# A change to a kernel

A Trainium2 kernel in Tile. Each change is traced through the code before it is run; then its result is given, and at the end why.

## The inputs

From the reference program:

~~~python
D_MODEL = 1024
BATCH = 1
SEQ = 256
DEPTH = 2
HEAD_DIM = 64
D_MIX = D_MODEL
POOL_WIDTH = D_MIX // 4
POOL_WINDOWS = (2, 4, 8, 16)
POOL_GROUP = POOL_WIDTH // len(POOL_WINDOWS)
MOBA_WIDTH = D_MIX // 4
MOBA_HEADS = MOBA_WIDTH // HEAD_DIM
MOBA_BLOCK = 256
MOBA_TOPK = 3
MOBA_QCHUNK = 32
DIL_WIDTH = D_MIX // 4
DIL_HEADS = DIL_WIDTH // HEAD_DIM
DILATIONS = ((128, 1), (512, 4), (2048, 16))
CONV_WIDTH = D_MIX - POOL_WIDTH - MOBA_WIDTH - DIL_WIDTH
CONV_KERNEL = 31
ROPE_THETA = 500000.0
ROPE_DIMS = HEAD_DIM // 4
D_FF = 2816
RMS_EPS = 1e-6
LN_EPS = 1e-5
NEG_INF = -1e30
OFF_POOL = 0
OFF_MOBA = OFF_POOL + POOL_WIDTH
OFF_DIL = OFF_MOBA + 3 * MOBA_WIDTH
OFF_CONV = OFF_DIL + 3 * DIL_WIDTH
D_IN = OFF_CONV + 2 * CONV_WIDTH
GRID_W = 64
CTX_LEN = 256
EPS = 1e-6
NEG_INF_2 = -1e30
MIX_WIDTH = D_MODEL
A_GROUPS = 4
A_CHUNK = 128
A_WIDTH = MIX_WIDTH // 2
A_GDIM = A_WIDTH // A_GROUPS
B_HEADS = 8
B_WIDTH = MIX_WIDTH - A_WIDTH
B_HDIM = B_WIDTH // B_HEADS
def setup_inputs(seed=0):
    out = dict(first_inputs(seed))
    for name, value in second_inputs(seed + 1).items():
        if name != "x":
            out[name + "_2"] = value
    return out
def setup_inputs(seed=0):
    import zlib
    import numpy as np
    out = dict(_drawn_inputs(seed))
    spreads = {}
    factors = {'conv_b': 6.396,
     'conv_ln_b': 8.0,
     'a_b_s_2': 3.235,
     'a_v_g_2': 5.624,
     'b_rpb_2': 6.343,
     'c_q_g_2': 8.0,
     'c_k_g_2': 8.0,
     'conv_b_2': 5.417}
    for name, (base, spread) in spreads.items():
        noise = np.random.default_rng([zlib.crc32(name.encode()), seed]).standard_normal(out[name].shape)
        drawn = base * np.exp(spread * noise) if base else spread * noise
        out[name] = __import__('jax').numpy.asarray(drawn.astype(out[name].dtype))
    for name, factor in factors.items():
        out[name] = (out[name] * factor).astype(out[name].dtype)
    return out
~~~

## The kernel

This version passes the check below. Parts that the changes do not touch are left out, as marked.

~~~python
import math
from contextlib import ExitStack
import numpy as np
import concourse.bass as bass
import concourse.tile as tile
from concourse import mybir
F32 = mybir.dt.float32
F32R = mybir.dt.float32r
I32 = mybir.dt.int32
AF = mybir.ActivationFunctionType
ALU = mybir.AluOpType
AX = mybir.AxisListType
PSUM = bass.MemoryType.PSUM
NOSYNC = mybir.DependencyInfo(mybir.DependencyClass.NoSync, mybir.DependencyReason.DATA)
D, DFF, S = 1024, 2816, 256
KD, KF = D // 128, DFF // 128
# ... lines 17 to 20 left out
def _const_tables():
    col = {}
    parts = []
    def put(name, arr):
        arr = np.asarray(arr, np.float32).reshape(128, -1)
        o = sum(p.shape[1] for p in parts)
        col[name] = (o, o + arr.shape[1])
        parts.append(arr)
    put("ident", np.eye(128))
# ... lines 30 to 36 left out
    w = np.stack([np.repeat(wnd[j], 64) for j in range(2)], axis=1).astype(np.float64)
# ... lines 38 to 47 left out
    return np.ascontiguousarray(np.concatenate(parts, axis=1)), col
# ... lines 49 to 55 left out
def _cols(v):
    v = np.asarray(v)
    return np.ascontiguousarray(v.reshape(-1, 128).T)
# ... lines 59 to 64 left out
def _layout(inputs):
    x = {n: np.asarray(v) for n, v in inputs.items()}
    a = {n: x[n] for n in _PLAIN}
    a["x"] = x["x"].reshape(S, D)
    a["ctx_2"] = x["ctx_2"].reshape(S, D)
    a["pos"] = x["positions"].reshape(2, 128).T
    for f in ("ffn1", "ffn2"):
        for n in ("gate", "up"):
            a[f"{f}_{n}"] = np.stack([_fm(w, 0, DFF) for w in x[f"{f}_{n}"]])
        a[f"{f}_down"] = np.stack([_tm(w, 0, D) for w in x[f"{f}_down"]])
    a["w_in_fm"] = np.stack([np.concatenate([_fm(w, 1792, 2304), _fm(w, 0, 256)]) for w in x["w_in"]])
    a["w_in_tm"] = np.stack([_tm(w, 256, 1792) for w in x["w_in"]])
    a["w_out"] = x["w_out"].reshape(2, 4, 2, 128, D).transpose(0, 1, 3, 2, 4)
# ... lines 78 to 80 left out
    a["w_out_ab"] = _tm(x["w_out_ab_2"][0], 0, D)
    a["w_qkv"] = _tm(x["w_qkv_c_2"][0], 0, 1536)
    a["w_out_c"] = _tm(x["w_out_c_2"][0], 0, D)
    a["w_up"] = np.stack([_fm(w, 0, 2 * DFF) for w in x["w_up_2"]])
    a["w_down"] = np.stack([_tm(w, 0, D) for w in x["w_down_2"]])
    col, parts = {}, []
    def put(name, arr):
        o = sum(p.shape[1] for p in parts)
        col[name] = (o, o + arr.shape[1])
        parts.append(arr)
    for n in ("ffn1_norm", "mix_norm", "ffn2_norm", "pool_scale", "conv_w", "conv_b", "conv_ln_g",
              "conv_ln_b", "a_v_g_2", "conv_w_2", "conv_b_2", "norm_g_2", "c_2", "c_ctx_2", "b_ada_2"):
# ... lines 93 to 100 left out
    return {n: np.ascontiguousarray(v) for n, v in a.items()}, col, ccol
_PLAIN = ["final_norm", "w_ada_2", "b_ada_2", "norm_g_2", "a_b_s_2", "c_q_g_2", "c_k_g_2"]
def build(tc, a, out, col, ccol, stop=99):
    nc = tc.nc
    V, A, P, T = nc.vector, nc.scalar, nc.gpsimd, nc.tensor
    with ExitStack() as ctx:
        _build(ctx, tc, nc, V, A, P, T, a, out, col, ccol, stop)
def _build(ctx, tc, nc, V, A, P, T, a, out, col, ccol, stop):
    def pool(name, bufs, space=None, stack=None, side=None):
        kw = dict(space=space) if space is not None else {}
        if side is not None:
            kw["side"] = side
        return (stack or ctx).enter_context(tc.tile_pool(name=name, bufs=bufs, reuse_waits="tile", **kw))
    const = pool("const", 1)
# ... lines 115 to 119 left out
    cst = const.tile([128, a["consts"].shape[1]], F32, name="cst")
    nc.sync.dma_start(cst, a["consts"])
    par = const.tile([128, a["params"].shape[1]], F32, name="par")
    nc.sync.dma_start(par, a["params"])
    def C(name):
        lo, hi = ccol[name]
        return cst[:, lo:hi]
    def pcol(name, i):
        lo, _ = col[name]
        return par[:, lo + i:lo + i + 1]
    ident = C("ident")
    def load_w(src, split=2):
        _, k, n = src.shape
        raw = wraw.tile([128, 2048], F32, name="raw")[:, :k * n].rearrange("p (k n) -> p k n", n=n)
        nc.sync.dma_start(raw, src)
        hi = whi.tile([128, 2048], F32R, name="hi")[:, :k * n].rearrange("p (k n) -> p k n", n=n)
        lo = wlo.tile([128, 2048], F32R, name="lo")[:, :k * n].rearrange("p (k n) -> p k n", n=n)
        step = -(-k // split)
        for k0 in range(0, k, step):
            s = slice(k0, min(k, k0 + step))
            A.activation(hi[:, s], raw[:, s], AF.Copy)
            V.tensor_tensor(lo[:, s], raw[:, s], hi[:, s].bitcast(F32), op=ALU.subtract)
        return hi, lo
    def mm3(ps, l, r, li, ri, start, stop):
        lh, ll = l[0][li], l[1][li]
        rh, rl = r[0][ri], r[1][ri]
        f = T.matmul(ps, lh, rh, start=start, stop=False, skip_group_check=True)
        T.matmul(ps, lh, rl, start=False, stop=False, skip_group_check=True)
        e = T.matmul(ps, ll, rh, start=False, stop=stop, skip_group_check=True)
# ... lines 149 to 151 left out
    def split(hi, lo, src, scale=None):
        A.activation(hi, src, AF.Copy)
        V.tensor_tensor(lo, src, hi.bitcast(F32), op=ALU.subtract)
    def rsqrt(v, n, root=1.0):
        y, t, w, z = (small.tile([128, n], F32, name=f"rs{i}", tag=f"rs{i}_{n}") for i in range(4))
        V.tensor_scalar(y.bitcast(I32), v.bitcast(I32), -0.5, float(0x5F3759DF), op0=ALU.mult, op1=ALU.add)
        V.tensor_tensor(t, y, y, op=ALU.mult)
        V.tensor_scalar(z, y, 0.375, None, op0=ALU.mult)
        V.tensor_tensor(t, t, v, op=ALU.mult)
        V.scalar_tensor_tensor(w, t, 10.0 / 3.0, t, op0=ALU.subtract, op1=ALU.mult)
        V.scalar_tensor_tensor(y, w, 5.0, z, op0=ALU.add, op1=ALU.mult)
        V.tensor_tensor(t, y, y, op=ALU.mult)
        V.tensor_scalar(z, y, -0.5 * root, None, op0=ALU.mult)
        V.tensor_tensor(t, t, v, op=ALU.mult)
        V.scalar_tensor_tensor(w, t, 3.0, z, op0=ALU.subtract, op1=ALU.mult)
        return w
    def rstd(ssum, n, count, eps):
        v = small.tile([128, n], F32, name="rv", tag=f"rv{n}")
        V.tensor_scalar(v, ssum, count * eps, None, op0=ALU.add)
        return rsqrt(v, n, math.sqrt(count))
    xs = res.tile([128, 2, D], F32, name="xs")
# ... lines 173 to 181 left out
    def rms_cols(ss, t0, nt):
        v = small.tile([128, nt], F32, name="ssv", tag=f"ssv{nt}")
        V.scalar_tensor_tensor(v, ss[:, t0:t0 + nt, 0], D * 1e-6, ss[:, t0:t0 + nt, 1],
                               op0=ALU.add, op1=ALU.add)
        return rsqrt(v, nt, math.sqrt(D))
    def prenorm1(gname, l, work, tp):
        ss = sumsq((0, 1), work)
        for k in range(0, KD, 2):
            ps = tp.tile([128, 2, 256], F32, name="xtp", tag="tp")
            for kk in range(2):
                for tt in range(2):
                    T.transpose(ps[:, kk, tt * 128:(tt + 1) * 128],
                                xs[:, tt, (k + kk) * 128:(k + kk + 1) * 128], ident)
            for kk in range(2):
                g = pcol(gname, l * KD + k + kk)
                hi, lo = xT[0][:, k + kk, :256], xT[1][:, k + kk, :256]
                A.activation(hi, ps[:, kk], AF.Copy, scale=g)
                V.scalar_tensor_tensor(lo, ps[:, kk], g, hi.bitcast(F32),
# ... lines 200 to 202 left out
        for tt in range(2):
            T.matmul(pr[:, tt * 128:(tt + 1) * 128], r[:, tt:tt + 1].to_broadcast([128, 128]), ident,
# ... lines 205 to 208 left out
    def fm_pair(mm, w, mcols, n, name):
        ps = mm.tile([128, 2, n], F32, name=name, tag="mm")
        last = None
        for j in range(2):
            for k in range(KD):
                f, e = mm3(ps[:, j], w, xT, (slice(None), k, slice(j * 128, (j + 1) * 128)),
                           (slice(None), k, slice(0, n)), k == 0, k == KD - 1)
# ... lines 216 to 218 left out
        return ps
    def ffn1(gname, wg, wu, wd, l):
        with ExitStack() as st:
            work = pool("fwork", 2, stack=st, side="right")
# ... lines 223 to 228 stand in the diff
            hT = [hp.tile([128, KF, 256], F32R, name=n) for n in ("hTh", "hTl")]
            for m in range(0, KF, 2):
                cg = load_w(wg[m // 2])
                cu = load_w(wu[m // 2])
                pg = fm_pair(mm, cg, m, 256, "pg")
                pu = fm_pair(mm, cu, m, 256, "pu")
                g = work.tile([128, 2, 256], F32, name="g")
                V.tensor_tensor(g, pg, rb[:, None, :].to_broadcast([128, 2, 256]), op=ALU.mult)
                A.activation(g, g, AF.Silu)
# ... lines 238 to 243 stand in the diff
                    k1 = min(KF, k0 + 4)
                    cd = load_w(wd[half][:, k0:k1])
                    for k in range(k0, k1):
# ... lines 247 to 255 stand in the diff
            pi = w.tile([128, 2], I32, name="pi")
            nc.sync.dma_start(pi, a["pos"])
            pf = w.tile([128, 2], F32, name="pf")
            V.tensor_copy(pf, pi)
# ... lines 260 to 264 left out
            V.tensor_scalar(kk, ang, 1.0 / TWO_PI, big, op0=ALU.mult, op1=ALU.add)
# ... lines 266 to 272 left out
            for c in left:
                V.scalar_tensor_tensor(ang, kk, -c, ang, op0=ALU.mult, op1=ALU.add)
            V.tensor_scalar(ang, ang, math.pi, -math.pi, op0=ALU.min, op1=ALU.max)
            sn = const.tile([128, 2, 8], F32, name="sn")
            A.activation(sn, ang, AF.Sin)
            V.scalar_tensor_tensor(ang, ang, -1.0, ang, op0=ALU.mult, op1=ALU.max)
            V.tensor_scalar(ang, ang, -1.0, math.pi / 2, op0=ALU.mult, op1=ALU.add)
            cs = const.tile([128, 2, 8], F32, name="cs")
            A.activation(cs, ang, AF.Sin)
        return cs, sn
    def bc_mid(ap, n):
        return ap[:, None, :].to_broadcast([128, n, ap.shape[-1]])
    def mixer1(l):
        w_fm, w_tm, w_out = a["w_in_fm"][l], a["w_in_tm"][l], a["w_out"][l]
        with ExitStack() as st:
            work = pool("mwork", 2, stack=st)
            keep = pool("mkeep", 1, stack=st)
            mm = pool("mmm", 4, PSUM, st)
            tp = pool("mtp", 3, PSUM, st)
            r, rb = prenorm1("mix_norm", l, work, tp)
            rb2 = rb[:, None, :].to_broadcast([128, 2, 256])
            mixT = [keep.tile([128, KD, 256], F32R, name=n) for n in ("mixh", "mixl")]
# ... lines 295 to 304 left out
            P.memset(hc[:, :, 0:30], 0.0)
            V.scalar_tensor_tensor(hc[:, :, 30:], gg, 1.0, ga, op0=ALU.add, op1=ALU.mult)
            yc = keep.tile([128, 2, 256], F32, name="yc")
            yp = keep.tile([128, 256], F32, name="yp")
            def tap(eng, dst, j, t, first):
# ... lines 310 to 312 left out
                else:
                    eng.scalar_tensor_tensor(dst, hc[:, j, t:t + 256], w, dst, op0=ALU.mult, op1=ALU.add)
            for t in range(NPOOL):
# ... lines 316 to 318 left out
                if t:
                    P.tensor_tensor(yp, yp, pr, op=ALU.add)
            todo = [(0, t) for t in range(31)] + [(1, t) for t in range(NPOOL, 31)]
            def taps(n):
                for _ in range(min(n, len(todo))):
# ... lines 324 to 330 stand in the diff
                    t1, t2 = v8[:, :, 0:8], v8[:, :, 8:16]
                    cb, sb = bc_mid(cs[:, tt], 8), bc_mid(sn[:, tt], 8)
                    rt = [work.tile([128, 8, 8], F32, name=f"rt{i}") for i in range(4)]
                    P.tensor_tensor(rt[0], t1, cb, op=ALU.mult)
                    P.tensor_tensor(rt[1], t2, sb, op=ALU.mult)
                    P.tensor_tensor(rt[2], t2, cb, op=ALU.mult)
                    P.tensor_tensor(rt[3], t1, sb, op=ALU.mult)
                    P.tensor_tensor(t1, rt[0], rt[1], op=ALU.subtract)
                    P.tensor_tensor(t2, rt[2], rt[3], op=ALU.add)
                    ps = tp.tile([128, 4, 128], F32, name="pqk", tag="tp")
                    for b in range(4):
                        T.transpose(ps[:, b], qkv[:, tt, qo + b * 128:qo + (b + 1) * 128], ident)
# ... lines 343 to 347 left out
                for grp in range(4):
                    qt, par = grp // 2, grp % 2
                    nk = 128 + 128 * qt
                    hs = slice(64 * par, 64 * par + 64)
                    ps = tp.tile([128, 2, nk], F32, name="ps", tag="tp")
                    for i in range(2):
                        T.matmul(ps[:, i], qkT[hs, i, qt * 128:qt * 128 + 128], qkT[hs, 2 + i, 0:nk],
                                 start=True, stop=True)
                    e = (e0, e1)[qt][:, 2 * par:2 * par + 2]
                    mk = mask[:, 0:128] if qt == 0 else mask[:, 128:384]
                    mc = slice(2 * grp, 2 * grp + 2)
                    V.scalar_tensor_tensor(e, ps, SCALE, bc_mid(mk, 2), op0=ALU.mult, op1=ALU.add)
                    V.reduce_max(mx[:, mc], e, axis=AX.X, negate=True)
                    for i in range(2):
                        c = mc.start + i
                        A.activation(e[:, i], e[:, i], AF.Exp, bias=mx[:, c:c + 1],
# ... lines 364 to 370 stand in the diff
                    ps = tp.tile([128, 4, 128], F32, name="ppt", tag="tp")
                    for h in range(4):
                        T.transpose(ps[:, h], src[:, h, ko:ko + 128], ident)
                    A.activation(dst, ps, AF.Copy)
                for j in range(2):
                    ps = tp.tile([128, 256], F32, name="pyv", tag="tp")
                    for s in range(2):
                        h, c = 2 * j + s, 2 * s + j
                        hs = slice(64 * s, 64 * s + 64)
                        T.matmul(ps[hs], qkv[:, 0, vo + h * 64:vo + h * 64 + 64], pt0[:, c], start=True,
                                 stop=False, skip_group_check=True)
                        T.matmul(ps[hs, 128:256], qkv[:, 1, vo + h * 64:vo + h * 64 + 64], pt1[:, c],
                                 start=False, stop=True, skip_group_check=True)
                    split(mixT[0][:, m0 + j], mixT[1][:, m0 + j], ps)
            qkv = keep.tile([128, 2, 1536], F32, name="qkv")
            for n in range(3):
                pq = [mm.tile([128, 512], F32, name="pq", tag="mm") for _ in range(2)]
                for k0 in (0, 4):
                    cw = load_w(w_tm[n][:, k0:k0 + 4])
                    for k in range(k0, k0 + 4):
                        for tt in range(2):
                            mm3(pq[tt], xT, cw, (slice(None), k, slice(tt * 128, tt * 128 + 128)),
                                (slice(None), k - k0), k == 0, k == KD - 1)
# ... lines 394 to 402 left out
            P.memset(up[:, :, 0:16], 0.0)
            V.tensor_tensor(up[:, :, 16:], pp, rb2, op=ALU.mult)
            s2 = work.tile([128, 2, 272], F32, name="s2", bufs=1)
            P.tensor_tensor(s2[:, :, 1:], up[:, :, 1:], up[:, :, :-1], op=ALU.add)
            s4 = work.tile([128, 2, 272], F32, name="s4", bufs=1)
            P.tensor_tensor(s4[:, :, 3:], s2[:, :, 3:], s2[:, :, 1:-2], op=ALU.add)
            s8 = work.tile([128, 272], F32, name="s8", bufs=1)
            P.tensor_tensor(s8[:, 7:], s4[:, 1, 7:], s4[:, 1, 3:-4], op=ALU.add)
            s16 = work.tile([128, 272], F32, name="s16", bufs=1)
            P.tensor_tensor(s16[:, 15:], s8[:, 15:], s8[:, 7:-8], op=ALU.add)
# ... lines 413 to 415 left out
            for j in range(2):
                for s in range(2):
                    hs = slice(64 * s, 64 * s + 64)
                    sv = sums[j][s]
                    e = work.tile([128, 16], F32, name="pe16")
                    P.tensor_tensor(e[hs], sv[:, 16:32], rc[hs, j], op=ALU.mult)
                    P.tensor_tensor(pl[hs, j, 0:16], e[hs], up[hs, j, 16:32], op=ALU.subtract)
                    V.scalar_tensor_tensor(pl[hs, j, 16:], sv[:, 32:], rw[hs, j:j + 1], up[hs, j, 32:],
                                           op0=ALU.mult, op1=ALU.subtract)
            for j in range(2):
                ps = tp.tile([128, 256], F32, name="pps", tag="tp")
                for s in range(2):
                    hs = slice(64 * s, 64 * s + 64)
                    T.matmul(ps[hs], poolw[hs, l, j, :], pl[hs, j, :], start=True, stop=True)
# ... lines 430 to 435 left out
            if NPOOL:
                V.tensor_tensor(yc[:, 1], yc[:, 1], yp, op=ALU.add)
            for j in range(2):
                A.activation(yc[:, j], yc[:, j], AF.Identity, scale=0.5, bias=pcol("conv_b", l * 2 + j))
            pm = tp.tile([128, 256], F32, name="pm", tag="tp")
            for j in range(2):
                T.matmul(pm, ones256, yc[:, j], start=j == 0, stop=j == 1)
# ... lines 443 to 447 left out
            for tt in range(2):
                for j in range(2):
                    T.matmul(pv[:, tt:tt + 1], sq[:, j, tt * 128:tt * 128 + 128], ones256[:, 0:1],
                             start=j == 0 and tt == 0, stop=j == 1, skip_group_check=True)
            rl = rstd(pv, 2, 1.0, 1e-5)
            prl = tp.tile([128, 256], F32, name="prl", tag="tp")
            for tt in range(2):
                T.matmul(prl[:, tt * 128:(tt + 1) * 128], rl[:, tt:tt + 1].to_broadcast([128, 128]),
                         ident, start=True, stop=True)
            for j in range(2):
                V.tensor_tensor(yc[:, j], yc[:, j], prl, op=ALU.mult)
                A.activation(yc[:, j], yc[:, j], AF.Identity, scale=pcol("conv_ln_g", l * 2 + j),
                             bias=pcol("conv_ln_b", l * 2 + j))
            th = work.tile([128, 2, 256], F32, name="th", tag="sq", bufs=1)
            A.activation(th, yc, AF.Tanh, scale=0.5)
            V.scalar_tensor_tensor(yc, th, 1.0, yc, op0=ALU.add, op1=ALU.mult)
# ... lines 464 to 466 left out
            po = [[mm.tile([128, 512], F32, name="po", tag="mm") for _ in range(2)] for _ in range(2)]
            order = (0, 6, 2, 4)
            for k0 in order:
                cw = load_w(w_out[k0 // 2])
                for k in (k0, k0 + 1):
                    for tt in range(2):
                        for half in range(2):
                            mm3(po[tt][half], mixT, cw, (slice(None), k, slice(tt * 128, tt * 128 + 128)),
                                (slice(None), k - k0, slice(half * 512, half * 512 + 512)),
                                k == order[0], k == order[-1] + 1)
            for half in range(2):
# ... lines 478 to 536 stand in the diff
    cs, sn = rope_tables()
    ones256 = const.tile([128, 128], F32, name="ones256")
    P.memset(ones256, 1.0 / 256)
    poolw = const.tile([128, 2, 2, 64], F32, name="poolw")
    nc.sync.dma_start(poolw, a["pool_w"])
    done = 0
    for l in range(2):
        for f in (lambda: ffn1("ffn1_norm", a["ffn1_gate"][l], a["ffn1_up"][l], a["ffn1_down"][l], l),
                  lambda: mixer1(l),
                  lambda: ffn1("ffn2_norm", a["ffn2_gate"][l], a["ffn2_up"][l], a["ffn2_down"][l], l)):
# ... lines 547 to 555 stand in the diff
        r = rms_cols(ss, 0, 2)
        for h in range(2):
            hs = slice(512 * h, 512 * h + 512)
            gB = work.tile([128, 512], F32, name="gB", tag="xv")
            nc.sync.dma_start(gB, row_bc(a["final_norm"][hs]))
            for tt in range(2):
                V.scalar_tensor_tensor(xs[:, tt, hs], xs[:, tt, hs], r[:, tt:tt + 1], gB,
                                       op0=ALU.mult, op1=ALU.mult)
    if stop <= 7:
# ... lines 565 to 571 stand in the diff
    nc.sync.dma_start(xc, a["ctx_2"].rearrange("(t p) d -> p t d", p=128))
    xT = [b2.tile([128, KD, 512], F32R, name=n) for n in ("xTh2", "xTl2")]
    def X(tt):
        return xs[:, tt] if tt < 2 else xc[:, tt - 2]
    def scale_cols(modc, v, l, gi):
        t = small.tile([128, KD, 2], F32, name="acol")
        lo = col["norm_g_2"][0] + (l * 4 + gi) * KD
        V.scalar_tensor_tensor(t, modc[:, v], 1.0, par[:, lo:lo + KD, None].to_broadcast([128, KD, 2]),
                               op0=ALU.add, op1=ALU.mult)
        return t
    def gate_rows(rows, i, ns, p):
        res_ = []
        for s in range(ns):
            t = p.tile([128, D], F32, name=f"gt{s}", bufs=1)
            nc.sync.dma_start(t, row_bc(rows[i, s].rearrange("j n -> (j n)")))
            res_.append(t)
        return res_
    def prenorm2(s, acol, modc, vsh, work, tp):
# ... lines 590 to 597 left out
        for t in range(2):
            V.tensor_scalar(dg[:, t], ident, r[:, t:t + 1], None, op0=ALU.mult)
        cs_ = slice(256 * s, 256 * s + 256)
        for k in range(0, KD, 2):
            ps = tp.tile([128, 2, 256], F32, name="xtp", tag="tp")
            v = work.tile([128, 2, 256], F32, name="xv")
            for kk in range(2):
                for t in range(2):
                    T.matmul(ps[:, kk, t * 128:(t + 1) * 128], X(2 * s + t)[:, (k + kk) * 128:(k + kk + 1) * 128],
                             dg[:, t], start=True, stop=True)
                A.activation(v[:, kk], ps[:, kk], AF.Identity, scale=acol[:, k + kk, s:s + 1],
                             bias=modc[:, vsh, k + kk, s:s + 1])
            split(xT[0][:, k:k + 2, cs_], xT[1][:, k:k + 2, cs_], v)
    def post_evict(src, tt, half, gB, ysb, ss, work):
        junk = work.tile([128, 512], F32, name="junk")
        A.activation(junk, src, AF.Square, accum_out=ss[:, tt, half:half + 1])
        V.tensor_tensor(ysb[:, tt, half * 512:(half + 1) * 512], src,
                        gB[:, half * 512:(half + 1) * 512], op=ALU.mult)
    def post_apply(s, ysb, ss, dst=None):
        r = rms_cols(ss, 2 * s, 2)
        for half in range(2):
            hs = slice(half * 512, half * 512 + 512)
            for t in range(2):
                tt = 2 * s + t
                V.scalar_tensor_tensor(X(tt)[:, hs], ysb[:, tt, hs], r[:, t:t + 1],
                                       X(tt)[:, hs], op0=ALU.mult, op1=ALU.add)
                if dst is not None:
                    nc.sync.dma_start(dst[t * 128:(t + 1) * 128, hs], X(tt)[:, hs])
    def tm_proj(mm, lhs, w, tts, nk, name, tail=0):
        ps = [mm.tile([128, 512], F32, name=name, tag="mm") for _ in tts]
        def one(t, k, cw, k0):
            mm3(ps[t], lhs, cw, (slice(None), k, slice(tts[t] * 128, tts[t] * 128 + 128)),
                (slice(None), k - k0), k == 0, k == nk - 1)
# ... lines 631 to 644 left out
    def fm_wide(mm, w, j, name, streams=(0, 1)):
        ps = mm.tile([128, 512], F32, name=name, tag="mm")
        for s in streams if len(streams) == 1 else (None,):
            cs_ = slice(0, 512) if s is None else slice(256 * s, 256 * s + 256)
            for k in range(KD):
                mm3(ps[:, cs_], w, xT, (slice(None), k, slice(j * 128, (j + 1) * 128)),
                    (slice(None), k, cs_), k == 0, k == KD - 1)
        return ps
    def softmax_t(e, den, tp, pt, qs, nkt):
        V.reciprocal(den, den)
        V.tensor_scalar(e, e, den, None, op0=ALU.mult)
        ps = tp.tile([128, nkt, 128], F32, name="ppt", tag="tp")
        for b in range(nkt):
            T.transpose(ps[:, b], e[:, b * 128:(b + 1) * 128], ident)
        A.activation(pt[:, :, qs], ps, AF.Copy)
    def out_norm(l, ns, w_out, rows, lhs):
        with ExitStack() as st:
            work = pool("nwork", 2, stack=st)
            keep = pool("nkeep", 1, stack=st)
            mm = pool("nmm", 7, PSUM, st)
            ysb = keep.tile([128, 2 * ns, D], F32, name="ysb")
            gt = gate_rows(rows, 0, ns, keep)
            ss = small.tile([128, 4, 2], F32, name="ss")
            for s in range(ns):
                tts = (2 * s, 2 * s + 1)
                for half in range(2):
                    po = tm_proj(mm, lhs, w_out[half], tts, KD, "po", tail=8 * half)
# ... lines 672 to 674 left out
    def mixer_even(l, modc, rows):
# ... lines 676 to 678 left out
        with ExitStack() as st:
            keep = pool("ekeep", 1, stack=st)
            qT = keep.tile([128, 4, 512], F32, name="qT")
            kT = keep.tile([128, 4, 512], F32, name="kT")
            vb = keep.tile([128, 4, 512], F32, name="vb")
            with ExitStack() as st2:
                work = pool("ework", 2, stack=st2)
                gm = pool("egm", 1, stack=st2)
                mm = pool("emm", 5, PSUM, st2)
                tp = pool("etp", 2, PSUM, st2)
                acol = scale_cols(modc, 1, l, 0)
                prenorm2(1, acol, modc, 0, work, tp)
                final_norm1(work)
                prenorm2(0, acol, modc, 0, work, tp)
                vn = gm.tile([128, 4, 512], F32, name="vn")
                pv = tm_proj(mm, xT, w_tm[0], (2, 3, 0, 1), KD, "pva", tail=8)
                st6 = small.tile([128, 4, 6], F32, name="st6")
                mv = small.tile([128, 4, 2], F32, name="mv")
# ... lines 697 to 704 left out
                u = gm.tile([128, 4, 512], F32, name="u")
                for base, dst, fn in ((0, u, AF.Gelu_apprx_tanh), (2, qT, AF.Copy), (4, kT, AF.Copy)):
                    for c in range(2):
                        cw = load_w(w_fm[base + c])
# ... lines 709 to 719 stand in the diff
                nc.sync.dma_start(bsB.rearrange("p g i -> p (g i)"),
                                  row_bc(a["a_b_s_2"][l // 2].rearrange("g i -> (g i)")))
                for g in range(4):
                    ps = tp.tile([128, 4, 128], F32, name="psg", tag="tp")
                    for tt in tts:
                        T.matmul(ps[:, tt], vn[:, tt, g * 128:(g + 1) * 128], wst[:, g], start=True, stop=True)
                    ya = work.tile([128, 4, 128], F32, name="ya", tag="junk")
                    V.scalar_tensor_tensor(ya, ps, pcol("a_v_g_2", g), bc_mid(bsB[:, g], 4),
                                           op0=ALU.mult, op1=ALU.add)
# ... lines 729 to 731 left out
            with ExitStack() as st2:
                work = pool("ework2", 2, stack=st2)
                sp = pool("esp", 3, PSUM, st2)
                tp = pool("etp2", 2, PSUM, st2)
                pyp = pool("epy", 2, PSUM, st2)
                for i in range(4):
                    py = [pyp.tile([128, 256], F32, name="pyb") for _ in range(2)]
                    for s in range(2):
                        h = 2 * i + s
                        hs = slice(64 * s, 64 * s + 64)
# ... lines 742 to 744 left out
                        for qt in range(2):
                            qs = slice(qt * 128, qt * 128 + 128)
                            ps = sp.tile([128, 512], F32, name="psx", tag="s")
                            T.matmul(ps, qT[hs, i, qs], kT[hs, i, :], start=True, stop=True)
                            e = work.tile([128, 512], F32, name="ex", bufs=4)
                            V.scalar_tensor_tensor(e[:, :256], ps[:, :256], SCALE, rp[:, qt], op0=ALU.mult,
                                                   op1=ALU.add)
                            A.activation(e[:, 256:], ps[:, 256:], AF.Copy, scale=SCALE)
                            mx = small.tile([128, 1], F32, name="mx1", bufs=8)
                            den = small.tile([128, 1], F32, name="den1", bufs=8)
                            V.reduce_max(mx, e, axis=AX.X, negate=True)
                            A.activation(e, e, AF.Exp, bias=mx, accum_out=den)
                            softmax_t(e, den, tp, ptx, qs, 4)
# ... lines 758 to 764 stand in the diff
                            T.matmul(ps, qT[hs, i, 256 + qt * 128:384 + qt * 128], kT[hs, i, 256:],
                                     start=True, stop=True)
                            mx = small.tile([128, 1], F32, name="mx1", bufs=8)
                            den = small.tile([128, 1], F32, name="den1", bufs=8)
                            V.reduce_max(mx, ps, axis=AX.X, negate=True)
                            V.tensor_scalar(mx, mx, SCALE, None, op0=ALU.mult)
                            e = work.tile([128, 256], F32, name="ec", bufs=4)
                            A.activation(e, ps, AF.Exp, bias=mx, scale=SCALE, accum_out=den)
                            softmax_t(e, den, tp, ptc, slice(qt * 128, qt * 128 + 128), 2)
# ... lines 774 to 784 stand in the diff
        A.activation(dst, ps, AF.Identity, scale=w[1], bias=pcol("conv_b_2", l * 2 * KF + m))
        p3 = ps.rearrange("p (s t) -> p s t", s=nseg)
        d3 = dst.rearrange("p (s t) -> p s t", s=nseg)
        V.scalar_tensor_tensor(d3[:, :, 1:], p3[:, :, :-1], w[0], d3[:, :, 1:], op0=ALU.mult, op1=ALU.add)
        V.scalar_tensor_tensor(d3[:, :, :-1], p3[:, :, 1:], w[2], d3[:, :, :-1], op0=ALU.mult, op1=ALU.add)
    def conv_ffn(l, ns, modc, rows, dst=None):
        w_up, w_down = a["w_up"][l], a["w_down"][l]
        n = 256 * ns
        groups = ((0, 8), (8, 16), (16, 22)) if ns == 2 else ((0, KF),)
        with ExitStack() as st:
            work = pool("cwork", 2, stack=st, side="right")
            keep = pool("ckeep", 1, stack=st, side="right")
            mm = pool("cmm", 6, PSUM, st)
            tp = pool("ctp", 2, PSUM, st)
            acol = scale_cols(modc, 4, l, 2)
            for s in range(ns):
                prenorm2(s, acol, modc, 3, work, tp)
            gt = gate_rows(rows, 1, ns, keep)
            ysb = keep.tile([128, 2 * ns, D], F32, name="ysb")
            ss = small.tile([128, 4, 2], F32, name="ss")
            gmax = max(g1 - g0 for g0, g1 in groups)
            hT = [keep.tile([128, gmax, n], F32R, name=nm) for nm in ("chh", "chl")]
            def act(pa, pg, ms, hi, lo, nseg, cs_):
                shape = [128, len(pa), 256 * nseg]
                ta = work.tile([128, 512], F32, name="ta")[:, :shape[1] * shape[2]]
                tg = work.tile([128, 512], F32, name="tg")[:, :shape[1] * shape[2]]
                ta, tg = (t.rearrange("p (j t) -> p j t", j=shape[1]) for t in (ta, tg))
# ... lines 812 to 814 left out
                A.activation(tg, tg, AF.Silu)
                V.tensor_tensor(ta, ta, tg, op=ALU.mult)
                split(hi, lo, ta)
            for g0, g1 in groups:
                for m in range(g0, g1, 2):
                    ca = load_w(w_up[m // 2])
                    cg = load_w(w_up[(KF + m) // 2])
                    hs = slice(m - g0, m - g0 + 2)
                    if ns == 1:
                        pa = fm_pair(mm, ca, m, 256, "pa")
                        pg = fm_pair(mm, cg, m, 256, "pg")
                        act([pa[:, 0], pa[:, 1]], [pg[:, 0], pg[:, 1]], (m, m + 1), hT[0][:, hs],
                            hT[1][:, hs], 1, None)
                        continue
                    for streams in (((0,), (1,)) if m == 0 else ((0, 1),)):
                        cs_ = slice(256 * streams[0], 256 * streams[-1] + 256)
# ... lines 831 to 836 left out
                for ttg in (((0, 1), (2, 3)) if last and ns == 2 else (tuple(range(2 * ns)),)):
                    for half in range(2):
                        hs = slice(half * 512, half * 512 + 512)
                        py = tm_proj(mm, hT, w_down[half][:, g0:g1], ttg, g1 - g0, "pyd",
                                     tail=6 if last and half else 0)
                        for t, tt in enumerate(ttg):
                            yv = ysb[:, tt, hs]
# ... lines 844 to 847 left out
                            else:
                                V.tensor_tensor(yv, py[t], yv, op=ALU.add)
# ... lines 850 to 853 left out
    def mixer_odd(l, modc, rows):
        w_qkv, w_out = a["w_qkv"], a["w_out_c"]
        mixT = xT
        with ExitStack() as st:
            keep = pool("okeep", 1, stack=st)
# ... lines 859 to 861 left out
            st2 = ExitStack()
            work = pool("owork", 2, stack=st2)
            kp = pool("okp", 1, stack=st2)
            mm = pool("omm", 5, PSUM, st2)
            tp = pool("otp", 3, PSUM, st2)
            gq = kp.tile([128, 2, 64], F32, name="gq")
            nc.sync.dma_start(gq[:, 0], row_bc(a["c_q_g_2"][l // 2]))
            nc.sync.dma_start(gq[:, 1], row_bc(a["c_k_g_2"][l // 2]))
            axc, axs = (C(n).rearrange("p (t d) -> p t d", t=2) for n in ("axc", "axs"))
            tab = kp.tile([128, 2, 2, 4, 32], F32, name="tab")
            for w in range(2):
                for tt in range(2):
                    for i, (src, o) in enumerate(((axc, 0), (axs, 32), (axs, 0), (axc, 32))):
                        P.tensor_tensor(tab[:, w, tt, i], src[:, tt], gq[:, w, o:o + 32], op=ALU.mult)
            acol = scale_cols(modc, 1, l, 0)
            for s in range(2):
                prenorm2(s, acol, modc, 0, work, tp)
            ssk = small.tile([128, 4, 4], F32, name="ssk")
            ssx = [small.tile([128, 2, 8], F32, name=f"ssx{c}") for c in range(2)]
            rq = []
            kr = kp.tile([128, 4, 256], F32, name="kr")
            qr = kp.tile([128, 2, D], F32, name="qr")
            def head_sumsq(src, dst, nh):
                sq = work.tile([128, nh, 64], F32, name="sq", tag=f"sq{nh}")
                A.activation(sq.rearrange("p h d -> p (h d)"), src, AF.Square)
                V.reduce_sum(dst, sq, axis=AX.X)
            def rope(src, tb, nh):
                t = [work.tile([128, nh, 32], F32, name=f"rp{i}", tag=f"rp{i}_{nh}") for i in range(4)]
                for i, o in enumerate((0, 32, 0, 32)):
                    V.tensor_tensor(t[i], src[:, :, o:o + 32], bc_mid(tb[:, i], nh), op=ALU.mult)
                return t
            def q_part(c):
                pq = tm_proj(mm, xT, w_qkv[c], (0, 1), KD, "pq")
                for tt in range(2):
# ... lines 896 to 898 left out
                    for i, (o, op) in enumerate(((0, ALU.subtract), (32, ALU.add))):
                        P.tensor_tensor(d4[:, :, :, o:o + 32],
# ... lines 901 to 903 left out
                    for b in range(4):
                        T.transpose(ps[:, b], qr[:, tt, c * 512 + b * 128:c * 512 + (b + 1) * 128], ident)
                    A.activation(qT[:, c * 4:c * 4 + 4, tt * 128:(tt + 1) * 128], ps, AF.Copy)
                r = rstd(ssx[c].rearrange("p t h -> p (t h)"), 16, 64, 1e-6)
                rs = small.tile([128, 16], F32, name=f"rq{c}")
                V.tensor_scalar(rs, r, SCALE, None, op0=ALU.mult)
                rq.append(rs.rearrange("p (t h) -> p t h", t=2))
            q_part(0)
            pk = tm_proj(mm, xT, w_qkv[2], (0, 1, 2, 3), KD, "pkv", tail=8)
# ... lines 913 to 917 left out
            for tt in range(4):
                k3 = kr[:, tt].rearrange("p (h d) -> p h d", d=64)
                V.tensor_tensor(k3, k3, rk[:, tt, :, None].to_broadcast([128, 4, 64]), op=ALU.mult)
                if tt < 2:
                    t = rope(k3, tab[:, 1, tt], 4)
                    V.tensor_tensor(k3[:, :, 0:32], t[0], t[1], op=ALU.subtract)
                    V.tensor_tensor(k3[:, :, 32:64], t[2], t[3], op=ALU.add)
# ... lines 925 to 927 left out
                for b in range(2):
                    T.transpose(ps[:, b], kr[:, tt, b * 128:(b + 1) * 128], ident)
                A.activation(kT[:, :, tt * 128:(tt + 1) * 128], ps, AF.Copy)
            q_part(1)
            st2.close()
            work = pool("owork2", 2, stack=st)
            sp = pool("osp", 3, PSUM, st)
            tp = pool("otp2", 3, PSUM, st)
            pyp = pool("opy", 2, PSUM, st)
            for i in range(8):
                py = pyp.tile([128, 256], F32, name="pyo")
                for s in range(2):
                    h = 2 * i + s
                    g = h // 4
                    j, par = (h // 8) * 4 + h % 4, g % 2
                    hs = slice(64 * par, 64 * par + 64)
                    pt = work.tile([128, 4, 256], F32, name="pto", bufs=3)
                    for qt in range(2):
                        qs = slice(qt * 128, qt * 128 + 128)
                        ps = sp.tile([128, 512], F32, name="pso")
                        T.matmul(ps, qT[hs, j, qs], kT[hs, g // 2, :], start=True, stop=True)
# ... lines 949 to 954 left out
                        A.activation(e, ps, AF.Exp, bias=mx, scale=sc, accum_out=den)
                        softmax_t(e, den, tp, pt, qs, 4)
                    for kt in range(4):
                        T.matmul(py[64 * s:64 * s + 64], vv[:, kt, g * 64:g * 64 + 64], pt[:, kt],
                                 start=kt == 0, stop=kt == 3, skip_group_check=True)
# ... lines 960 to 966 stand in the diff
        mixer_odd(1, *mods[1])
    if stop >= 11:
        conv_ffn(1, 1, *mods[1], dst=out)
    else:
        nc.sync.dma_start(out.rearrange("(t p) d -> p t d", p=128), xs)
def kernel(**inputs):
    import concourse.bacc as bacc
    from concourse.bass_utils import run_bass_kernel_spmd
    arrays, col, ccol = _layout(inputs)
    nc = bacc.Bacc("TRN2", target_bir_lowering=False, num_devices=1)
    aps = {n: nc.dram_tensor(f"in_{n}", v.shape, mybir.dt.from_np(v.dtype), kind="ExternalInput").ap()
           for n, v in arrays.items()}
    out = nc.dram_tensor("out_0", (S, D), F32, kind="ExternalOutput").ap()
    with tile.TileContext(nc) as tc:
        build(tc, aps, out, col, ccol)
    r = run_bass_kernel_spmd(nc, [{f"in_{n}": v for n, v in arrays.items()}], core_ids=[0])
    return r.results[0]["out_0"].reshape(1, S, D)
~~~

## The check

Each version is built for the chip and then run in the instruction-level simulator with its race detector on. The run must end, and the outputs must be finite and agree with the reference within bounds. A version can fail by a data race, a semaphore race, a deadlock, NaN or inf, wrong values, a read of memory that it has not written, or a refusal by the build. The simulator fills memory that was never written with NaN and refuses most reads of bytes that still belong to an earlier tile. Tile gives a tile its slot at its first write; tiles of one tag take their slots in the order in which the code first writes them, while other ready work may be reordered; a deadlock over slots is found when the kernel is built. The race detector takes semaphore waits and drains, with what follows from them, as order. Queue order serves between TensorE's matmuls and transposes, except in the row-tile case below; on another engine it does not order a compute instruction's write after an earlier compute instruction's read, whatever the distance. It also counts as data races, when nothing orders them, two engines on one PSUM bank and 32-partition quadrant, reads included; two matmuls from different row tiles of one tiling mode into one bank and quadrant; and two Pool instructions in which different Q7 cores both read or both write the same 16 partitions, the cores being counted from each operand's start partition. A wait on an engine's compute instruction covers its earlier compute instructions. Most reads of SBUF or PSUM bytes last written under another tensor's name are refused, padding included.

## Change 1, to the kernel above

~~~diff
--- before.py
+++ after.py
@@ -223,6 +223,9 @@
             hp = pool("fh", 1, stack=st, side="right")
             mm = pool("fmm", 5, PSUM, st)
             tp = pool("ftp", 2, PSUM, st)
+            ap = (pool("adaw", 3, stack=st, side="right"), pool("adab", 1, stack=st, side="right"),
+                  pool("adap", 1, PSUM, st))
+            side_work = (step for l_, v in [todo_ada.pop(0) for _ in range(3)] for step in ada(ap, l_, v))
             r, rb = prenorm1(gname, l, work, tp)
             rh = small.tile([128, 2], F32, name="rh")
             V.tensor_scalar(rh, r, 0.5, None, op0=ALU.mult)
@@ -238,6 +241,7 @@
                 h = work.tile([128, 2, 256], F32, name="h")
                 V.tensor_tensor(h, pu, g, op=ALU.mult)
                 split(hT[0][:, m:m + 2], hT[1][:, m:m + 2], h)
+                next(side_work, None)
             for half in range(2):
                 py = [mm.tile([128, 512], F32, name="py", tag="mm") for _ in range(2)]
                 for k0 in range(0, KF, 4):
@@ -247,9 +251,12 @@
                         for tt in range(2):
                             mm3(py[tt], hT, cd, (slice(None), k, slice(tt * 128, tt * 128 + 128)),
                                 (slice(None), k - k0), k == 0, k == KF - 1)
+                    next(side_work, None)
                 for tt in range(2):
                     xv = xs[:, tt, half * 512:(half + 1) * 512]
                     V.scalar_tensor_tensor(xv, py[tt], rh[:, tt:tt + 1], xv, op0=ALU.mult, op1=ALU.add)
+            for _ in side_work:
+                pass
     def rope_tables():
         with ExitStack() as st:
             w = pool("rwork", 1, stack=st)
@@ -324,7 +331,6 @@
                     j, t = todo.pop(0)
                     tap(V, yc[:, j], j, t, t == (0, NPOOL)[j])
             def attention(qo, vo, mask, m0):
-                fill(3)
                 qkT = keep.tile([128, 4, 256], F32, name="qkT", bufs=2)
                 for tt in range(2):
                     v8 = qkv[:, tt, qo:qo + 512].rearrange("p (h d) -> p h d", d=64)
@@ -364,7 +370,6 @@
                                      accum_out=den[:, c:c + 1])
                     V.reciprocal(den[:, mc], den[:, mc])
                     V.tensor_tensor(e, e, den[:, mc, None].to_broadcast([128, 2, nk]), op=ALU.mult)
-                fill(3)
                 pt0 = work.tile([128, 4, 256], F32, name="pt0", bufs=1)
                 pt1 = work.tile([128, 4, 128], F32, name="pt1", bufs=1)
                 for src, ko, dst in ((e0, 0, pt0[:, :, 0:128]), (e1, 0, pt0[:, :, 128:256]), (e1, 128, pt1)):
@@ -478,59 +483,62 @@
                 for tt in range(2):
                     xv = xs[:, tt, half * 512:(half + 1) * 512]
                     V.tensor_tensor(xv, xv, po[tt][half], op=ALU.add)
-    def row_bc(src):
-        return src.rearrange("(o d) -> o d", o=1).to_broadcast([128, src.shape[0]])
+    def row_bc(src, n=128):
+        return src.rearrange("(o d) -> o d", o=1).to_broadcast([n, src.shape[0]])
     scr = ctx.enter_context(tc.tile_pool(name="scr", bufs=1, space=bass.MemoryType.DRAM))
-    sc_c = const.tile([128, KD, 32], F32, name="sc_c")
+    sc_c = const.tile([128, 2, KD], F32, name="sc_c")
     for s, n in enumerate(("c_2", "c_ctx_2")):
         lo, hi = col[n]
-        A.activation(sc_c[:, :, s::2], par[:, lo:hi][:, :, None].to_broadcast([128, KD, 16]), AF.Silu)
-    ada_stack = ExitStack()
-    adaw = pool("adaw", 2, stack=ada_stack, side="right")
-    adab = pool("adab", 1, stack=ada_stack, side="right")
-    adap = pool("adap", 1, PSUM, ada_stack, side="right")
+        A.activation(sc_c[:, s], par[:, lo:hi], AF.Silu)
+    pick = const.tile([128, 2, 32], F32, name="pick")
+    P.memset(pick, 0.0)
+    for s in range(2):
+        P.memset(pick[:, s, s:s + 1], 1.0)
+    ones1 = pick[:, 0, 0:1]
     mods = [(const.tile([128, 6, KD, 2], F32, name=f"modc{l}"),
              scr.tile([2, 2, 2, 512], F32, name=f"rows{l}")) for l in range(2)]
-    def ada(l):
+    def ada(pools, l, v):
+        adaw, adab, adap = pools
         modc, rows = mods[l]
-        bias = adab.tile([128, 3, 512], F32, name="abias")
-        bsrc = a["b_ada_2"][l].rearrange("(g j n) -> j g n", g=3, j=4)
-        gp = adab.tile([128, 512], F32, name="agp")
-        for j in range(4):
-            nc.sync.dma_start(bias[32 * j:32 * j + 32], bsrc[j:j + 1].to_broadcast([32, 3, 512]))
-            src = a["norm_g_2"][l, 1 + 2 * (j // 2), (j % 2) * 512:(j % 2) * 512 + 512]
-            nc.sync.dma_start(gp[32 * j:32 * j + 32],
-                              src.rearrange("(o d) -> o d", o=1).to_broadcast([32, 512]))
-        for g in range(3):
-            ps = adap.tile([128, 512], F32, name="pada", tag="ada")
-            for k in range(KD):
-                raw = adaw.tile([128, 2048], F32, name="adaraw")
-                nc.sync.dma_start(raw, a["w_ada_2"][l][k * 128:(k + 1) * 128, g * 2048:(g + 1) * 2048])
-                for j in range(4):
-                    T.matmul(ps[32 * j:32 * j + 32], sc_c[:, k, :], raw[:, j * 512:(j + 1) * 512],
-                             start=k == 0, stop=k == KD - 1, skip_group_check=True,
-                             tile_position=(0, 32 * j))
-                if k < KD - 1:
-                    yield
-            V.tensor_tensor(bias[:, g], ps, bias[:, g], op=ALU.add)
-            pt = adap.tile([128, 4, 2, 2, 32], F32, name="padt", tag="ada")
-            for b in range(4):
-                T.transpose(pt[:, b].rearrange("p a b c -> p (a b c)"), bias[:, g, b * 128:(b + 1) * 128], ident)
-            for b in range(4):
-                V.tensor_copy(modc[:, 2 * g:2 * g + 2, b:KD:4, :], pt[:, b, :, :, 0:2])
-            if g > 0:
-                hs = slice(64 * (g - 1), 64 * g)
-                V.tensor_tensor(bias[hs, g], bias[hs, g], gp[hs], op=ALU.mult)
-                for jj in range(2):
-                    p0 = 64 * (g - 1) + 32 * jj
-                    nc.sync.dma_start(rows[g - 1, :, jj, :], bias[p0:p0 + 2, g, :])
-            yield
-    steps = ada(0), ada(1)
-    ada_on = [0]
-    def fill(n):
-        for _ in range(n):
-            if ada_on[0] < 2 and next(steps[ada_on[0]], True):
-                break
+        ns = 2 if l == 0 or v < 2 else 1
+        acc = [adab.tile([128, 1024], F32, name=f"aacc{s}") for s in range(ns)]
+        for k in range(KD):
+            raw = adaw.tile([128, 1024], F32, name="adaraw")
+            nc.sync.dma_start(raw, a["w_ada_2"][l][k * 128:(k + 1) * 128, v * 1024:(v + 1) * 1024])
+            for s in range(ns):
+                if k == 0:
+                    V.tensor_scalar(acc[s], raw, sc_c[:, s, k:k + 1], None, op0=ALU.mult)
+                else:
+                    V.scalar_tensor_tensor(acc[s], raw, sc_c[:, s, k:k + 1], acc[s], op0=ALU.mult,
+                                           op1=ALU.add)
+            if k < KD - 1:
+                yield
+        if v % 3 < 2:
+            ps = adap.tile([128, KD, 2], F32, name="pac", tag="ada")
+            for s in range(ns):
+                for k in range(KD):
+                    T.matmul(ps[:, k, s:s + 1], acc[s][:, k * 128:(k + 1) * 128], ones1, start=True, stop=True)
+            lo = col["b_ada_2"][0] + (l * 6 + v) * KD
+            V.tensor_tensor(modc[:, v, :, 0:ns], ps[:, :, 0:ns],
+                            par[:, lo:lo + KD, None].to_broadcast([128, KD, ns]), op=ALU.add)
+        else:
+            i = v // 3
+            br = adab.tile([64, 512], F32, name="abr")
+            gp = adab.tile([64, 512], F32, name="agp")
+            ps = adap.tile([64, 512], F32, name="par_", tag="ada")
+            for j in range(2):
+                rs, hs = slice(32 * j, 32 * j + 32), slice(512 * j, 512 * j + 512)
+                nc.sync.dma_start(br[rs], row_bc(a["b_ada_2"][l, v * D + 512 * j:v * D + 512 * j + 512], 32))
+                nc.sync.dma_start(gp[rs], row_bc(a["norm_g_2"][l, 1 + 2 * i, hs], 32))
+                for s in range(ns):
+                    T.matmul(ps[rs], pick[:, s], acc[s][:, hs], start=s == 0, stop=s == ns - 1,
+                             skip_group_check=True, tile_position=(0, 32 * j))
+            V.tensor_tensor(br, ps, br, op=ALU.add)
+            V.tensor_tensor(br, br, gp, op=ALU.mult)
+            for j in range(2):
+                nc.sync.dma_start(rows[i, :, j, :], br[32 * j:32 * j + 2, :])
+        yield
+    todo_ada = [(l, v) for l in range(2) for v in range(6)]
     b1 = ExitStack()
     xtp1 = pool("xt1", 1, stack=b1)
     xT = [xtp1.tile([128, KD, 256], F32R, name=n) for n in ("xTh", "xTl")]
@@ -547,9 +555,6 @@
             if done < stop:
                 f()
             done += 1
-    for _ in steps[0]:
-        pass
-    ada_on[0] = 1
     b1.close()
     def final_norm1(work):
         ss = sumsq((0, 1), work)
@@ -565,7 +570,6 @@
         with ExitStack() as st:
             final_norm1(pool("nw", 1, stack=st))
         nc.sync.dma_start(out.rearrange("(t p) d -> p t d", p=128), xs[:, 0:2, :])
-        ada_stack.close()
         return
     b2 = pool("b2", 1)
     xc = b2.tile([128, 2, D], F32, name="xc")
@@ -709,11 +713,9 @@
                         for j in range(2):
                             ps = fm_wide(mm, cw, j, "pfm")
                             A.activation(dst[:, 2 * c + j], ps, fn)
-                        fill(1)
                 pv = tm_proj(mm, xT, w_tm[1], tts, KD, "pvb")
                 for tt in tts:
                     A.activation(vb[:, tt], pv[tt], AF.Copy)
-                fill(1)
                 wst = gm.tile([128, 4, 128], F32, name="wst")
                 nc.sync.dma_start(wst, a["a_w_s_t"])
                 bsB = gm.tile([128, 4, 128], F32, name="bsB")
@@ -758,7 +760,6 @@
                         for kt in range(4):
                             T.matmul(py[0][hs], vb[:, kt, h * 64:h * 64 + 64], ptx[:, kt], start=kt == 0,
                                      stop=kt == 3, skip_group_check=True)
-                        fill(2)
                         ptc = work.tile([128, 2, 256], F32, name="ptc")
                         for qt in range(2):
                             ps = sp.tile([128, 256], F32, name="psc", tag="s")
@@ -774,11 +775,9 @@
                         for kt in range(2):
                             T.matmul(py[1][hs], vb[:, 2 + kt, h * 64:h * 64 + 64], ptc[:, kt], start=kt == 0,
                                      stop=kt == 1, skip_group_check=True)
-                        fill(1)
                     for j in range(2):
                         cs_ = slice(256 * j, 256 * j + 256)
                         split(mixT[0][:, 4 + i, cs_], mixT[1][:, 4 + i, cs_], py[j])
-                fill(99)
         out_norm(l, 2, w_out, rows, mixT)
     def conv_taps(ps, m, l, dst, nseg):
         w = [pcol("conv_w_2", (l * 3 + t) * 2 * KF + m) for t in range(3)]
@@ -960,7 +959,6 @@
                 split(mixT[0][:, i, :256], mixT[1][:, i, :256], py)
         out_norm(l, 1, w_out, rows, mixT)
     mixer_even(0, *mods[0])
-    ada_stack.close()
     if stop >= 9:
         conv_ffn(0, 2, *mods[0])
     if stop >= 10:
~~~

### Trace

1. Hunks in order.
 - `ffn1` opens pools `adaw` (3 bufs), `adab` (1) and `adap` (1 PSUM bank), and pops three `(l, v)` jobs. `next(side_work, None)` follows each pair of columns and each down chunk, and a drain loop ends the function.
 - `attention` loses two `fill(3)`.
 - `row_bc` gains `n`, `sc_c` becomes `[128, 2, KD]`, and `pick` and `ones1` are new. `ada(pools, l, v)` is rewritten around VectorE accumulators `aacc0` and `aacc1`, and `todo_ada` is new.
 - The draining of `steps[0]`, `ada_on`, all `ada_stack.close()` calls and the other `fill` calls go.

2. Does every job run before its reader? `todo_ada` has 12 entries and `ffn1` is called four times: (0,0..2), (0,3..5), (1,0..2), (1,3..5). The list comprehension is the generator's outermost iterable, so the pops happen at its creation. Each job yields 7 times in the k loop and once at the end, so 24 steps in all. The m loop takes 11 and the two halves take 6 each, giving 23; `for _ in side_work: pass` takes the rest. All of `mods` is traced before `b1.close()`, and `mixer_even` comes after.

3. Space. PSUM in `ffn1` is 5 + 2 + 1 = 8 banks, exactly full. `pac` is 64 bytes per partition and `par_` is 2048, so one bank each. SBUF: `adaw` 3 × 4 KiB and `adab` 4 + 4 + 2 + 2 KiB make 24 KiB. The removed pools held 2 × 8 + 6 + 2 = 24 KiB, and held it for longer. `sc_c` shrinks by more than `pick` adds. No growth.

4. Can the slots lock? `aacc0` has one buffer. Job v+1 writes it at k = 0, after job v's matmuls, which are traced earlier. `adaraw` rotates over three slots, and its fourth DMA waits for the VectorE reads of k = 0, also traced earlier. `abr` is overwritten only after the row DMAs to `rows`. Every wait points backwards in the trace, so there is no cycle.

5. Arithmetic of the column branch. At k = 0, `acc[s] = raw * sc_c[:, s, 0:1]`; k = 3 and k = 7 add their own 128 rows. The matmul has stationary `acc[s][:, k*128:(k+1)*128]` and moving `ones1`, which is `pick[:, 0, 0:1]`, set to 1.0. So output partition m is the sum over p of acc[p, 128k+m], the wanted column. The bias column is `(l * 6 + v) * KD + k`; a vector of 6144 per layer cut in 128s gives 48 columns per layer, so (1, 4, 7) reads column 48 + 32 + 7 = 87, which matches. Each matmul is a complete group with `start=True`. Clearing bits over the bank does no harm because nothing accumulates there; the Trainium skill's PSUM page says `first_mm` clears bits, not data.

6. Row branch. `pick[:, s]` is [128, 32] with ones in column s. Hence row 0 of each 32-row block is stream 0 and row 1 is stream 1. Blocks j = 0 and 1 lie in quadrants 0 and 1, so their `start` flags are independent, and both are column tiles of one row tile, at `(0, 32*j)`. With ns = 1, row 1 gets pick's zeros, then bias times gain, which is finite. All 64 rows of `br` and `gp` are filled by the two broadcast DMAs. `rows[i, :, j, :]` takes two rows, and i = v // 3 gives 0 for v = 2 and 1 for v = 5, as `gate_rows` asks.

7. Operands. VectorE reads one PSUM operand per instruction, and all SBUF inputs start at partition 0. GpSimd only does memsets on SBUF; the second memset overlaps the first on the same partitions and therefore on the same cores, and Tile tracks that dependency.

8. Are all of `modc`'s bytes written? `ns = 2 if l == 0 or v < 2 else 1`. For l = 0 every v writes both streams. For l = 1, v = 0 and 1 write both. For l = 1, v = 3 and v = 4 the write is `modc[:, v, :, 0:ns]` with ns = 1, so `modc[:, 3, :, 1]` and `modc[:, 4, :, 1]` of `modc1` have no writer. The removed code copied `pt[:, b, :, :, 0:2]`, both streams for all v.

9. Who reads those columns? In `mixer_odd`, `scale_cols(modc, 1, l, 0)` reads v = 1, both written, and `prenorm2` uses shift v = 0, both written. In `conv_ffn(1, 1, ...)`, `prenorm2` runs only for s = 0, so v = 3 is read at stream 0 alone. But before it stands `acol = scale_cols(modc, 4, l, 2)`, whose body is `V.scalar_tensor_tensor(t, modc[:, v], 1.0, par[...].to_broadcast([128, KD, 2]), ...)`. Its input `modc[:, 4]` is [128, KD, 2] whatever ns is. For l = 1 it takes eight values per partition at stream 1 that nothing wrote.

10. Does some earlier write cover them? `modc1` is a single tile in the `const` pool under its own name, with no memset printed. The simulator has NaN there. The result goes into `t[:, :, 1]`, which `prenorm2` does not use for s = 0, so output values would stay right. The read itself is still made, on every schedule.

11. Remaining places. Printed `fill` calls are all removed; whether an omitted line holds one cannot be seen. `final_norm1` and the layer 0 path are unaffected.

12. Weighing. The only fault found is the read of `modc1[:, 4, :, 1]` at the start of the last `conv_ffn`, independent of schedule. Its result is a dead NaN column, so an on-the-way NaN report is the near alternative, but the cause is an unwritten read. Forecast: the version fails there, as a read of never-written memory.

Verdict before the run: it reads memory that it has not written, or goes out of bounds (chance of passing: 8 in 100).

### Result

The version read memory that it had not written, or went out of bounds.

~~~text
RuntimeError: Attempt to read data for sbuf tensor modc1_90 (id: 12) accessed memory that's partially uninitialized
~~~

## Trying a fix

Steps 8 to 10 found it: the tensor `modc1_90` in the message is layer 1's `modc1`, "partially uninitialized" at `modc[:, 4, :, 1]`. `scale_cols` must read only `ns` streams. Limiting this reader, rather than widening `ns` in `ada`, keeps the skipped work skipped.

~~~diff
--- before.py
+++ after.py
@@ -578,8 +578,9 @@
     def X(tt):
         return xs[:, tt] if tt < 2 else xc[:, tt - 2]
-    def scale_cols(modc, v, l, gi):
+    def scale_cols(modc, v, l, gi, ns=2):
         t = small.tile([128, KD, 2], F32, name="acol")
         lo = col["norm_g_2"][0] + (l * 4 + gi) * KD
-        V.scalar_tensor_tensor(t, modc[:, v], 1.0, par[:, lo:lo + KD, None].to_broadcast([128, KD, 2]),
+        V.scalar_tensor_tensor(t[:, :, 0:ns], modc[:, v, :, 0:ns], 1.0,
+                               par[:, lo:lo + KD, None].to_broadcast([128, KD, ns]),
                                op0=ALU.add, op1=ALU.mult)
         return t
@@ -796,5 +797,5 @@
             mm = pool("cmm", 6, PSUM, st)
             tp = pool("ctp", 2, PSUM, st)
-            acol = scale_cols(modc, 4, l, 2)
+            acol = scale_cols(modc, 4, l, 2, ns)
             for s in range(ns):
                 prenorm2(s, acol, modc, 3, work, tp)
~~~

With `ns` = 1 the last `conv_ffn` reads and writes stream 0 only, and `prenorm2` takes `acol` at s = 0 alone. The mixers keep the default of 2, where v = 1 has both streams. No tile or pool grows. The remaining risks are a left-out line of `prenorm2` that reads `acol` or the v = 3 shift whole, and a later fault that this refusal hid. Both seem unlikely, so a pass is expected. Chance of passing: 87 in 100.

The patched version passed the check.

The pass confirms that the read in `scale_cols` was the fault and that no later one was hidden behind it. It also answers the forecast's guess at left-out lines: the check met no read of the missing stream. The patch cures the fault by removing the read. It adds no order and gives up no part of the change. Setting `ns` = 2 for v = 4 in `ada` is another place. The patched version was not run on a chip.

## Why change 1 failed

The rule that decides is the stated check's refusal to read memory that the version has not written; whether the result is used does not matter. Before the change, `modc[:, 2 * g:2 * g + 2, b:KD:4, :]` was copied from `pt[:, b, :, :, 0:2]`, both streams for each v.

A chip would not get a wrong output from this: stale bytes would reach only `t[:, :, 1]`, which `acol[:, k + kk, s:s + 1]` with s = 0 does not take.

The trace in hindsight. The forecast was right. Step 8 found the hole and step 9 the reader, by following `ns` from the writer to a helper that ignored it; step 10 separated a dead result from a read that still happens. Step 8 is wrong where it says that for l = 0 every v writes both streams: for v = 2 and v = 5 the row branch writes `rows` and nothing of `modc`, in either layer. The printed code reads `modc` only at v = 0, 1, 3 and 4, so this hole has no reader there. The counts in steps 2, 3 and 5 hold. Step 10 relied on "no memset printed", and the message settles that doubt. Step 12's alternative of a NaN report is settled too: the unwritten read is refused. Step 11 left open a `fill` call in an omitted line; the patched version built and passed, so no such call was reached.

To carry over. When a change stops computing a part of a shared tile that some calls do not need, follow that tile into every helper and compare the slice read with the slice written for each call. A helper that reads the full width on VectorE fails this check when nothing has written the extra part, even if the extra result is never used.
